# A change to a kernel

A Trainium2 kernel in raw Bass. Each change is traced through the code before it is run; then its result is given, and at the end why.

## The inputs

From the reference program:

~~~python
D_MODEL = 1024
BATCH = 1
SEQ = 1024
DEPTH = 1
DEC_BATCH = 8
DEC_SEQ = 1
PAST_LEN = 1024
PAGE_SIZE = 128
HEAD_DIM = 64
H_A = 8
KV_A = 2
G_A = H_A // KV_A
H_B = 8
WINDOW_A = 128
DILATIONS = ((128, 1), (512, 4), (2048, 16))
WINDOW_B = 2048
BLOCK = 128
BAND = 128
ROT_DIM = HEAD_DIM // 4
ROPE_THETA = 500000.0
Q_A = H_A * HEAD_DIM
K_A = KV_A * HEAD_DIM
Q_B = H_B * HEAD_DIM
D_MIX = Q_A + Q_B
D_IN = Q_A + 2 * K_A + 3 * Q_B
SPLITS = (Q_A, Q_A + K_A, Q_A + 2 * K_A, Q_A + 2 * K_A + Q_B, Q_A + 2 * K_A + 2 * Q_B)
PEER_HEADS = 8
PEER_QDIM = 256
N_KEYS = 128
N_EXPERTS = N_KEYS * N_KEYS
PEER_TOPK = 16
PEER_CHUNK = 128
EPS = 1e-6
kernel_name = 'hymba_swa_sink_dilated_peer_step'
_drawn_inputs = setup_inputs
def setup_inputs(seed: int = 0) -> dict:
    key = jax.random.key(seed)
    ks = jax.random.split(key, 17)
    nrm = lambda k, shape, scale: scale * jax.random.normal(k, shape, jnp.float32)
    w_a_buf = min(WINDOW_A, PAST_LEN)
    w_b_buf = min(WINDOW_B, PAST_LEN)
    return {
        'x_prompt': nrm(ks[0], (BATCH, SEQ, D_MODEL), 1.0),
        'x_sample': nrm(ks[1], (DEC_BATCH, DEC_SEQ, D_MODEL), 1.0),
        'cache_swa_kv': nrm(ks[2], (DEPTH, DEC_BATCH, w_a_buf, 2, KV_A, HEAD_DIM), 1.0),
        'cache_dil_kv': nrm(ks[3], (DEPTH, DEC_BATCH, w_b_buf, 2, H_B, HEAD_DIM), 1.0),
        'attn_norm': 1.0 + nrm(ks[4], (DEPTH, D_MODEL), 0.02),
        'w_in': nrm(ks[5], (DEPTH, D_MODEL, D_IN), D_MODEL ** -0.5),
        'sinks': nrm(ks[6], (DEPTH, H_A), 0.5),
        'out_norm_a': 1.0 + nrm(ks[7], (DEPTH, Q_A), 0.02),
        'out_norm_b': 1.0 + nrm(ks[8], (DEPTH, Q_B), 0.02),
        'w_out': nrm(ks[9], (DEPTH, D_MIX, D_MODEL), D_MIX ** -0.5),
        'ffn_norm': 1.0 + nrm(ks[10], (DEPTH, D_MODEL), 0.02),
        'peer_w_q': nrm(ks[11], (DEPTH, D_MODEL, PEER_HEADS * PEER_QDIM), D_MODEL ** -0.5),
        'peer_sub_keys': nrm(ks[12], (DEPTH, PEER_HEADS, 2, N_KEYS, PEER_QDIM // 2), (PEER_QDIM // 2) ** -0.5),
        'peer_u': nrm(ks[13], (DEPTH, N_EXPERTS, D_MODEL), D_MODEL ** -0.5),
        'peer_v': nrm(ks[14], (DEPTH, N_EXPERTS, D_MODEL), PEER_HEADS ** -0.5),
        'final_norm': 1.0 + nrm(ks[15], (D_MODEL,), 0.02),
    }
def setup_inputs(seed=0):
    import zlib
    import numpy as np
    out = dict(_drawn_inputs(seed))
    spreads = {}
    factors = {'sinks': 6.324,
     'out_norm_a': 10.429,
     'out_norm_b': 10.375,
     'ffn_norm': 10.481,
     'final_norm': 8.112}
    for name, (base, spread) in spreads.items():
        noise = np.random.default_rng([zlib.crc32(name.encode()), seed]).standard_normal(out[name].shape)
        drawn = base * np.exp(spread * noise) if base else spread * noise
        out[name] = jnp.asarray(drawn.astype(out[name].dtype))
    for name, factor in factors.items():
        out[name] = (out[name] * factor).astype(out[name].dtype)
    return out
~~~

## The kernel

This version passes the check below. Parts that the changes do not touch are left out, as marked.

~~~python
import math
from contextlib import ExitStack
import concourse.bass as bass
from concourse import mybir
F32 = mybir.dt.float32
U32 = mybir.dt.uint32
I32 = mybir.dt.int32
ALU = mybir.AluOpType
ACT = mybir.ActivationFunctionType
AX_X = mybir.AxisListType.X
P = 128
D = 1024
NT = 8
NS = 8
# ... lines 15 to 29 left out
GROUPS = ((0,), (1, 2), (3, 4), (5, 6), (7, SAMPLE))
ORDER = tuple(t for g in GROUPS for t in g)
OI = {t: i for i, t in enumerate(ORDER)}
RING = 7
ROWS = 3
# ... lines 35 to 38 left out
SLOT = {t: (i - 1) % SLOTS for t, i in OI.items()}
PLACE_IN_GROUP = {t: s for g in GROUPS for s, t in enumerate(g)}
GROUP_OF = {t: g for g, group in enumerate(GROUPS) for t in group}
PARTS = tuple((c, half) for c in CHUNKS for half in range(2))
EARLY = 1
# ... lines 44 to 47 left out
for _g in range(len(GROUPS)):
    if _g > EARLY:
# ... lines 50 to 57 left out
W_AT = {x: (b, i) for b in range(4) for i, x in enumerate(W_LOADS[b])}
# ... lines 59 to 64 left out
def projection_stages(g):
    out, later = [], []
    def ripe(now):
        for item in [x for x in later if x[0] <= now]:
            out.append(item[1])
# ... lines 70 to 73 left out
    for c, half in PARTS:
        if c == CHUNKS[0] and half:
            out += [("xm", g, 0), ("xr", g, 0)]
        for t in GROUPS[g]:
            out.append(("z", (c, half), t))
            now += 1
            ripe(now)
            if half:
                later.append((now + 1, ("ze", c, t)))
# ... lines 83 to 105 left out
def norm_stages(t):
    return [("n1", t, 0, 0, 0.0, 0.0), ("n2", t, 0, 1, 0.0, 3.0), ("n3", t, 0, 1, 0.0, 0.0),
# ... lines 108 to 116 left out
    return out + norm_stages(SAMPLE)
def output_stages(g):
    first = [[("o", t, 0, 0, 7.0, 0.0), ("o", t, 1, 0, 7.0, 0.0)] for t in GROUPS[g]]
    out = list(first[0])
    for i, t in enumerate(GROUPS[g]):
        after = first[i + 1] if i + 1 < len(first) else [None, None]
        out += [("ox", t, 0, 2, 0.0, 1.3), after[0], ("os", t, 0, 1, 0.0, 0.0), ("on", t, 0, 1, 0.0, 3.0), after[1],
                ("oh", t, 0, 0, 0.0, 1.4), ("ht", t, 0, 1, 3.2, 0.0), ("hv", t, 0, 1, 0.0, 0.0)]
    return [s for s in out if s]
def ranking_stages(g):
    group = GROUPS[g]
    wide = 3.3 if len(group) == 1 else 3.9
    keys = 0.4 * len(group)
    def scores(h):
        if g == 0:
            return [("q", 0, 2 * h, 0, 3.0, 0.0), ("qe", 0, 2 * h, 0, 0.0, 0.0), ("qt", 0, 2 * h, 0, 0.7, 0.0),
                    ("qc", 0, 2 * h, 0, 0.0, 0.0), ("k", 0, 2 * h + 1, 0, 0.9, 0.0), ("ke", 0, 2 * h + 1, 0, 0.0, 0.0)]
        out = []
        for i in (2 * h, 2 * h + 1):
            out += [("q", g, i, 0, wide, 0.0), ("qe", g, i, 1, 0.0, 0.0), ("k", g, i, 1, keys, 0.0),
                    ("ke", g, i, 1, 0.0, 0.0)]
        return out
    def ranks(h):
        out = []
        tiles = prompt_of(group)
        for t in tiles:
            out += [("r0", g, h, 0, 0.0, 3.3, t), ("r1", g, h, 0, 0.0, 2.2, t)]
        out += [("r2", g, h, 0, 0.0, 1.9, tiles), ("r3", g, h, 0, 0.0, 2.0, tiles)]
        return out + [("ge", g, h, 0, 0.0, 0.0), ("gd", g, h, 1, 0.0, 0.9)]
    out = scores(0)
    for h in range(HEADS):
        one, other = ranks(h), scores(h + 1) if h + 1 < HEADS else []
        while one or other:
            if len(one) >= len(other):
                out.append(one.pop(0))
            else:
                out.append(other.pop(0))
    return out
def base_of(g):
    out = projection_stages(g) if g != EARLY else []
    for t in prompt_of(GROUPS[g]):
# ... lines 158 to 164 stand in the diff
    PHASES += [(ranking_stages(_g - 1)[FIRST_HEAD if _g == 1 else 0:], base_of(_g)), (output_stages(_g),)]
PHASES.append((ranking_stages(LAST) + [(kind, 0, 0) for kind in ("sr0", "sr1", "sr2", "sr3", "sge", "sgd")],))
AHEAD = NT * P
PLACES = NT * P + NS + 8
def pick_u(p):
    if p < AHEAD:
        return ("f", p)
    if p < AHEAD + NS:
        return ("s", p - AHEAD)
    if p < NT * P + NS:
        return ("f", p - NS)
    return None
def tile_of(pick):
    return SAMPLE if pick[0] == "s" else pick[1] // P
def final_at(p):
    pick = pick_u(p)
    if pick is None:
        return None
    if pick[0] == "s":
        return SAMPLE if pick[1] == NS - 1 else None
    return pick[1] // P if pick[1] % P == P - 1 else None
def times_of(s):
    kind, a, b = s[:3]
    sample = SAMPLE in (a, b) if kind in ("ze", "z") else a == SAMPLE
    n = a + 1 if kind in ("s", "sm", "se", "p", "pe", "v") else 0
    first = n == 1
    group = GROUPS[a] if kind in ("q", "qe", "k", "ke", "ge", "gd") else ()
    if kind == "z":
        return (("PE", 1.9 if a[0] == "kva" else 3.6),)
    if kind == "ze":
        return (("ACT", 0.7),) + ((("DVE", 1.7),) if a != "vb" else ())
    if kind == "o":
        return (("PE", 7.2),)
    if kind == "r0":
        return (("DVE", 3.4),)
    return {
        "xq": (("ACT", 1.4),), "xg": (("DVE", 2.7),), "xm": (("PE", 2.6 * len(GROUPS[a] if kind == "xm" else ())),),
        "xr": (("DVE", 3.4),), "zt": (("PE", 0.5 if a == "kva" else 1.8),),
        "zv": (("ACT", 0.35 if a == "kva" else 0.65),),
        "s": (("PE", 0.8 if first else 0.6 + 0.25 * n),), "sm": (("DVE", 1.9 if first else 1.3 + 0.14 * n),),
        "se": (("ACT", 1.4 if first else 1.3 + 0.12 * n),), "p": (("PE", 0.9 if first else 0.8 + 0.4 * n),),
        "pe": (("ACT", 0.5 if first else 0.9 + 0.12 * n),), "v": (("PE", 0.7 if first else 0.7 + 0.3 * n),),
        "vd": (("DVE", 0.6),), "vo": (("ACT", 0.6),),
        "n1": (("ACT", 1.5),), "n2": (("DVE", 2.9),), "n3": (("ACT", 1.3),), "nt": (("PE", 3.3),), "ng": (("ACT", 2.4),),
        "ox": (("DVE", 1.35),), "os": (("ACT", 1.3),), "on": (("DVE", 2.9),), "oh": (("DVE", 1.4),),
# ... lines 210 to 212 left out
        "ke": (("ACT", 0.4),), "r1": (("DVE", 2.4),), "r2": (("DVE", 2.0),), "r3": (("DVE", 2.1),),
        "ge": (("ACT", 0.3),), "gd": (("DVE", 0.9),),
# ... lines 215 to 220 left out
def merged(queues):
# ... lines 222 to 227 left out
    while any(queues):
        i = max((i for i, q in enumerate(queues) if q), key=lambda i: -(1.0 - work(queues[i]) / total[i]) * spread[i])
        out.append(queues[i].pop(0))
# ... lines 231 to 233 left out
HOP = 0.15
def filled(first, second):
    taken = second.index(("z", ("kb", 1), GROUPS[EARLY][-1])) + 1
# ... lines 237 to 240 left out
    ends, free, next_ = ({}, {}), {}, [0, 0]
    def begin(i):
        n = next_[i]
        ready = max([ends[i][m] + HOP for m in known[i][n]], default=0.0)
        return max(ready, free.get(times_of(lines[i][n])[0][0], 0.0))
    while next_[0] < len(first) or next_[1] < len(second):
# ... lines 247 to 249 left out
        elif next_[1] < len(second):
            i = 1 if begin(1) + times_of(second[next_[1]])[0][1] <= begin(0) + SLACK else 0
            if first[next_[0]][0] == "n1" and next_[1] < taken:
# ... lines 253 to 255 left out
        for on, time in times_of(lines[i][n]):
            now = free[on] = max(now, free.get(on, 0.0)) + time
        ends[i][n] = now
        next_[i] += 1
        out.append(lines[i][n])
    return out
def places_in(stages):
    return {s[:3] + tuple(s[6:7]): n for n, s in enumerate(stages)}
def inputs_of(n, stages, places):
# ... lines 265 to 271 left out
        before = [m for m in range(n) if stages[m][0] == k]
        return before[-back:-back + 1] if back > 1 else before[-1:]
    two = 2 if kind in ("s", "sm", "p", "pe", "v", "vd") and a == 0 else 1
    early = kind in ("z", "zt") and GROUP_OF[b] == EARLY
    if kind == "z":
        return at("xg", b, 0) + last("ze") + ([] if early else last("sm") + last("ox"))
    if kind == "ze":
        return at("z", (a, 1), b) + last("zt") + at("xr", GROUP_OF[b], 0)
    if kind == "zt":
        if early:
            return at("ze", a, b) + last("zv")
        return at("ze", a, b) + items("zv", 2) + last("pe") + last("hv") + last("ng")
    if kind == "zv":
        return at("zt", a, b)
    if kind == "s":
        return (last("zv") + last("ze") if b == 0 else []) + items("sm", two) + items("vo", two) + last("ox")
# ... lines 288 to 301 left out
    if kind == "q":
        return last("hv") + last("ke") + last("vo")
# ... lines 304 to 310 left out
        return at("qe", a, b) if a else at("qc", a, b - 1)
    if kind == "ke":
        return at("k", a, b) + [m for m in range(n) if stages[m][0] == "r0"][-len(prompt_of(GROUPS[a])) - 1:-len(prompt_of(GROUPS[a]))]
    if kind == "r0":
        return at("ke", a, 2 * b + 1)
    if kind == "ge":
        return last("r1")
    if kind == "gd":
        return at("ge", a, b)
    return {
        "xq": last("nt") + (last("v") if a % 2 else []), "xg": at("xq", a, 0),
        "xm": last("xq") + (last("vo") if a != EARLY else []), "xr": last("xm"),
        "n1": last("vo") + last("so") + last("p"), "n2": last("n1"), "n3": last("n2"), "nt": last("n3") + last("pe"),
        "ng": last("nt"), "o": last("ng") + last("ox") + last("sm"), "ox": last("o"), "os": last("ox") + last("nt"),
        "on": last("os"), "oh": last("on"), "ht": last("oh") + last("ng") + last("hv"), "hv": last("ht"),
        "sin": last("v") + last("oh") + last("n3"), "ssc": last("smul") + last("sm"), "ssm": last("ssc"), "sse": last("ssm"),
        "ssd": last("sse"), "spr": last("ssd") + last("ng"), "spe": last("spr"), "spv": last("spe"), "sod": last("spv"),
        "sfo": last("sod"), "so": last("sfo"), "sr0": last("ke"), "sge": last("sr1"), "sgd": last("sge"),
    }.get(kind, [])
def weights_of(n):
    s = BASE[n]
    if s[0] == "z" and s[2] == GROUPS[GROUP_OF[s[2]]][0]:
        chunks = [("in", GROUP_OF[s[2]], s[1])]
    elif s[0] == "o" and s[1] == GROUPS[GROUP_OF[s[1]]][0]:
        chunks = [("out", GROUP_OF[s[1]], (s[2], half)) for half in range(2)]
    elif s[0] == "q" and s[2] % 2 == 0:
        chunks = [("q", s[1], s[2] // 2)]
    else:
        chunks = []
    out = []
    for chunk in chunks:
        if chunk in W_AT and W_AT[chunk][1]:
            b, i = W_AT[chunk]
            out.append(AT[user_of(W_LOADS[b][i - 1])])
    return out
def user_of(chunk):
    kind, g, part = chunk
    if kind == "in":
        return "z", part, GROUPS[max(g, EARLY)][-1]
    if kind == "out":
        return "o", GROUPS[g][-1], part[0]
    return "k", g, 2 * part + 1
BASE = [s for phase in PHASES for s in (filled(*phase) if phase[-1] == projection_stages(EARLY) else merged(phase))]
AT = places_in(BASE)
ENGINES = ("PE", "ACT", "DVE")
LINES = {"PE": ("weigh",), "ACT": ("gate", "diag", "seed", "final"), "DVE": ("weigh", "final", "dot")}
URGENT = {"gate": 0.4, "seed": 0.55, "diag": 0.5, "weigh": 0.6, "final": 0.7, "dot": 1.0}
PACE = 2.75
PE_BIAS = -1.0
RELOAD = 8.0
GATE_PE, GATE_DVE = 1.15, 1.45
DIAGS = 6
DMA8 = 2.55
POOL = 1.4
FETCH = 12.0
class Planner:
    def __init__(self):
        self.on_pe = {}
        self.order = {e: [] for e in ENGINES}
        self.free = dict.fromkeys(ENGINES, 0.0)
        self.parts = {e: [(n, i, time) for n, s in enumerate(BASE) for i, (on, time) in enumerate(times_of(s)) if on == e]
                      for e in ENGINES}
        self.inputs = [inputs_of(n, BASE, AT) for n in range(len(BASE))]
        self.weights = [weights_of(n) for n in range(len(BASE))]
        self.frees = [m for x in self.weights for m in x]
        self.base = dict.fromkeys(ENGINES, 0)
        self.part_end, self.begins = {}, {}
        self.given = {}
        for n, s in enumerate(BASE):
            if s[0] == "r3":
                self.given.update({(t, s[2]): n for t in s[6]})
            if s[0] == "gd":
                self.given.update({("g", t, s[2]): n for t in GROUPS[s[1]]})
            if s[0] == "sgd":
                self.given[SAMPLE, 0] = n
        self.picks = {(e, k): self.pick_line(e, k) for e in ENGINES for k in LINES[e]}
        self.pick = dict.fromkeys(self.picks, 0)
        self.ends = {}
        self.landed, self.sent, self.dma, self.pool = {}, 0, 0.0, 0.0
        self.gathers = [p for p in range(PLACES) if pick_u(p) is not None]
        self.others = []
        self.deadlines()
    def transfers_of(self, n):
        s = BASE[n]
        if s[0] == "ze" and s[1] in ("kb", "vb"):
# ... lines 396 to 402 stand in the diff
        return 0.0
    def deadlines(self):
        self.by = []
        cost = [sum(time for on, time in times_of(s) if on != "ACT") for s in BASE]
        marks = [(self.given[0, 0], 0)]
        for t in ORDER[1:]:
            p = [p for p in range(PLACES) if pick_u(p) is not None and tile_of(pick_u(p)) == t][0]
            for h in range(HEADS if t != SAMPLE else 1):
                n = self.given[t, h]
                if n > marks[-1][0]:
                    marks.append((n, max(p + TOPK * h - 10, 1)))
        total = [sum(cost[:n + 1]) for n, _ in marks]
        i = 0
        self.by = [0.0] * (marks[0][0] + 1)
        while i + 1 < len(marks):
            j = max(range(i + 1, len(marks)), key=lambda j: (total[j] - total[i]) / (marks[j][1] - marks[i][1]))
            done = 0.0
            for n in range(marks[i][0] + 1, marks[j][0] + 1):
                done += cost[n]
                self.by.append(marks[i][1] + (marks[j][1] - marks[i][1]) * done / (total[j] - total[i]))
            i = j
        self.by += [PLACES] * (len(BASE) - len(self.by))
        for n, p in marks[1:]:
            reach = {n: 0.0}
            for m in range(n, -1, -1):
                if m in reach:
                    own = sum(time + HOP for _, time in times_of(BASE[m]))
                    for k in self.inputs[m]:
                        reach[k] = max(reach.get(k, 0.0), reach[m] + own)
            for m, us in reach.items():
                self.by[m] = min(self.by[m], p - us / PACE)
    def pick_line(self, e, k):
        places = [p for p in range(PLACES) if pick_u(p) is not None]
        finals = [final_at(p) for p in places if final_at(p) is not None]
        if k == "dot":
            return [("dot", p, 1.31) for p in places]
        if k == "weigh":
            return [("weigh", p, 1.85 if e == "PE" else 1.36) for p in places]
        if k == "diag":
            return [("diag", p, 0.42) for p in places]
        if k == "gate":
            return [("gate", p, GATE_DVE) for p in places]
        if k == "seed":
            return [("seed", p, 0.42) for p in places if pick_u(p)[0] == "f"]
        return [(kind, t, time) for t in finals for kind, time in
                ((("fsq", 1.3),) if e == "ACT" else (("fsum", 1.4), ("fscale", 2.8), ("frows", 1.4)))]
    def ready_stage(self, e):
# ... lines 450 to 452 left out
        if i:
            return self.part_end[n, i - 1] + HOP if (n, i - 1) in self.part_end else None
        ready = 0.0
        for m in self.inputs[n]:
            key = (m, len(times_of(BASE[m])) - 1)
            if key not in self.part_end:
                return None
            ready = max(ready, self.part_end[key] + HOP)
        if BASE[n][0] == "sr0":
            ready += 9.0
        if BASE[n][0] in ("smul", "spv") and BASE[n][2] == 0:
            m = n - 1 if BASE[n][0] == "spv" or BASE[n][1] == 0 else AT["smul", BASE[n][1] - 1, 1]
            if BASE[n][0] == "spv" and BASE[n][1] == 0:
                m = AT["smul", NS - 1, 1]
            if BASE[n][0] == "spv" and BASE[n][1] > 0:
                m = AT["spv", BASE[n][1] - 1, 0]
            end = self.part_end.get((m, 0))
            if end is None:
                return None
            ready = max(ready, end + FETCH)
        if BASE[n][0] == "r3":
            for t in BASE[n][6]:
                if OI[t] >= SLOTS and ("fsum", ORDER[OI[t] - SLOTS]) not in self.ends:
                    return None
        for m in self.weights[n]:
            if (m, 0) not in self.part_end:
                return None
            ready = max(ready, self.part_end[m, 0] + 6.0)
        if BASE[n][0] == "ox":
            t = BASE[n][1]
            if t == SAMPLE:
                ready = max(ready, self.part_end[AT["n3", t, 0], 0] + FETCH)
            elif t >= ROWS:
                if ("frows", t - ROWS) not in self.ends:
                    return None
                ready = max(ready, self.ends["frows", t - ROWS] + 2 * FETCH)
        return ready
    def ready_pick(self, e, line):
        while self.pick[e, line] < len(self.picks[e, line]):
            kind, p, _ = self.picks[e, line][self.pick[e, line]]
            if kind == "dot":
                return self.landed.get(p)
            if kind == "gate":
                if ("dot", p) not in self.ends:
                    return None
                u = pick_u(p)
                n = self.given[("g", u[1] // P, u[1] % P // TOPK) if u[0] == "f" else (SAMPLE, 0)]
                at = self.part_end.get((n, len(times_of(BASE[n])) - 1))
                if self.on_pe[p] and u[0] == "f":
                    return max(self.ends["seed", p], self.ends["dot", p]) if ("seed", p) in self.ends else None
                return None if at is None else max(at, self.ends["dot", p])
            if kind == "seed":
                if p not in self.on_pe:
                    return None
                if not self.on_pe[p]:
                    self.pick[e, line] += 1
                    continue
                u = pick_u(p)
                n = self.given["g", u[1] // P, u[1] % P // TOPK]
                at = self.part_end.get((n, len(times_of(BASE[n])) - 1))
                older = [q for q in sorted(self.on_pe) if self.on_pe[q] and q < p][-DIAGS:1 - DIAGS]
                if older and len([q for q in self.on_pe if self.on_pe[q] and q < p]) >= DIAGS:
                    if ("weigh", older[0]) not in self.ends:
                        return None
                    at = None if at is None else max(at, self.ends["weigh", older[0]])
                return at
            if kind == "fsum":
                mine = [q for q in range(PLACES) if pick_u(q) is not None and tile_of(pick_u(q)) == p]
                if any(("weigh", q) not in self.ends for q in mine):
                    return None
                return max(self.ends["weigh", q] for q in mine)
            if kind == "fsq":
                return self.ends.get(("fsum", p))
            if kind == "fscale":
                return self.ends.get(("fsq", p))
            if kind == "frows":
                return self.ends.get(("fscale", p))
            gate = self.ends.get(("gate", p))
            if gate is None:
                return None
            if self.on_pe[p] != (e == "PE" or kind == "diag"):
                self.pick[e, line] += 1
                continue
            if kind == "diag":
                return gate
            if e == "PE":
                t = tile_of(pick_u(p))
                if OI[t] and ("fsum", ORDER[OI[t] - 1]) not in self.ends:
                    return None
                free = self.ends["fsum", ORDER[OI[t] - 1]] if OI[t] else 0.0
                return max(free, self.ends["diag", p]) if ("diag", p) in self.ends else None
            return gate
        return None
    def share(self, p, at):
        if pick_u(p)[0] == "s":
            self.on_pe[p] = True
            return
        waits = {"PE": 0.5, "DVE": 0.0}
        for q in range(max(p - RING, 0), p):
            if q in self.on_pe and ("weigh", q) not in self.ends:
                waits["PE" if self.on_pe[q] else "DVE"] += 1.85 if self.on_pe[q] else 1.36
        for q in range(p, min(p + RING, PLACES)):
            if pick_u(q) is not None and ("dot", q) not in self.ends and self.landed.get(q, at + 1.0) <= at:
                waits["DVE"] += 1.31
        for e in waits:
            waits[e] += max(self.free[e], at)
            for n, i, time in self.parts[e][self.base[e]:self.base[e] + 12]:
                if self.by[n] <= p:
                    waits[e] += time
        self.on_pe[p] = waits["PE"] + PE_BIAS <= waits["DVE"]
    def send(self):
        if self.sent == len(self.gathers):
            return False
        p = self.gathers[self.sent]
        ready = self.pool
        u = pick_u(p)
        need = (SAMPLE, 0) if u[0] == "s" else (u[1] // P, u[1] % P // TOPK)
        n = self.given[need]
        key = (n, len(times_of(BASE[n])) - 1)
        if key not in self.part_end:
            return False
        ready = max(ready, self.part_end[key] + (HOP if u[0] == "f" else 12.0))
        if self.sent < RING:
            if self.sent < len(HELD):
                last = AT["z", HELD[self.sent], GROUPS[EARLY][-1]]
                if (last, 0) not in self.part_end:
                    return False
                ready = max(ready, self.part_end[last, 0] + HOP)
        else:
            done = self.ends.get(("weigh", self.gathers[self.sent - RING]))
            if done is None:
# ... lines 584 to 591 stand in the diff
        self.dma = max(self.dma, ready + 1.3) + (DMA8 if u[0] == "f" else DMA8 + 1.33)
        self.landed[p] = self.dma + 1.6
        self.sent += 1
        return True
    def plan(self):
        while True:
            while self.send():
                pass
            best = None
            for e in ENGINES:
                stage = self.ready_stage(e)
                now = self.free[e]
                first = None
                if stage is not None:
                    n = self.parts[e][self.base[e]][0]
                    first = (max(now, stage), 0 if self.by[n] <= self.place() else 2, "stage")
                for line in LINES[e]:
                    pick = self.ready_pick(e, line)
                    if pick is not None:
                        other = (max(now, pick), URGENT[line], line)
                        first = other if first is None else min(first, other)
                if first is not None and (best is None or first[:2] < best[0][:2]):
                    best = (first, e)
            if best is None:
                break
            (at, _, what), e = best
            if what == "stage":
                n, i, time = self.parts[e][self.base[e]]
                self.base[e] += 1
                self.begins.setdefault(n, at)
                self.part_end[n, i] = self.free[e] = at + time
                if i + 1 == len(times_of(BASE[n])):
                    us = self.transfers_of(n) + 2.6 * self.frees.count(n)
                    if us:
                        self.others.append((at + time + 0.5, us))
                self.order[e].append(("stage", n))
            else:
                kind, p, time = self.picks[e, what][self.pick[e, what]]
                if kind == "dot":
                    self.share(p, at + time + GATE_PE)
                if kind == "gate" and self.on_pe[p] and pick_u(p)[0] == "f":
                    time = GATE_PE
                self.pick[e, what] += 1
                self.ends[kind, p] = at + time + HOP
                self.free[e] = at + time
                self.order[e].append((kind, p))
# ... lines 638 to 642 left out
    def engine_order(self, e):
        out, n = [], 0
        for kind, x in self.order[e]:
            if kind == "stage":
                out += [("stage", BASE[m]) for m in range(n, x + 1)]
                n = x + 1
            else:
                out.append((kind, x))
        return out + [("stage", s) for s in BASE[n:]]
    def in_time(self):
        at = [(self.part_end[n, len(times_of(s)) - 1], 0, n, ("stage", s)) for n, s in enumerate(BASE)]
        latest = 0.0
        for p in range(PLACES):
            latest = max(latest, self.ends.get(("dot", p), latest))
            at.append((latest, 1, p, ("place", p)))
        for t in ORDER:
            at.append((self.ends["frows", t], 2, t, ("final", t)))
            at.append((self.ends["frows", t] + RELOAD, 3, t, ("reload", t)))
# ... lines 661 to 665 left out
Z_ITEMS = [(s[1][0], s[2]) for s in BASE if s[0] == "z" and s[1][1]]
Z_PARTS = {s[1:3]: i + 1 for i, s in enumerate(s for s in BASE if s[0] == "z")}
ZI = {x: i for i, x in enumerate(Z_ITEMS)}
ZBUF = {x: i for i, x in enumerate(x for x in Z_ITEMS if x[0] != "vb" or x[1] == SAMPLE)}
ROPED = {x: i for i, x in enumerate(x for x in Z_ITEMS if x[0] != "vb")}
ZT = {x: i for i, x in enumerate(x for x in Z_ITEMS if x[0] != "vb" and x[1] != SAMPLE)}
R3 = [s for s in BASE if s[0] == "r3"]
RANKED = {(t, s[2]): i + 1 for i, s in enumerate(R3) for t in s[6]}
PICKS = [p for p in range(PLACES) if pick_u(p) is not None]
ENTRY = {p: i for i, p in enumerate(PICKS)}
PE_PLACES = [p for p in PICKS if ON_PE[p]]
PE_ORD = {p: i for i, p in enumerate(PE_PLACES)}
DVE_ORD = {p: i for i, p in enumerate(p for p in PICKS if not ON_PE[p])}
GATES = [s for s in BASE if s[0] == "gd"]
GATED = {(t, s[2]): i + 1 for i, s in enumerate(GATES) for t in prompt_of(GROUPS[s[1]])}
def pe_through(t):
    upto = [p for p in PE_PLACES if OI[tile_of(pick_u(p))] <= OI[t]]
    return len(upto), sum(tile_of(pick_u(p)) == t for p in upto)
def build(nc, x_all, xT_all, cache_swa, cache_dil, w_in, sinks, w_out, w_q, keys, peer_uv, ident, gain_cols,
          ffn_gain, final_gain, rope_cs, mask_b, mask_a, mask_sb, mask_sa, iota16, eye8, eye_tok, head_mask, h_rows,
          y_p, y_s, swa_p, dil_p, swa_s, dil_s):
    with ExitStack() as ctx:
# ... lines 688 to 696 left out
        def scratch(name, shape):
            return nc.dram_tensor(name, shape, F32, kind="Internal").ap()
# ... lines 699 to 785 left out
        xT_flat = {t: T[:, GROUP_OF[t] % 2, GROUPS[GROUP_OF[t]].index(t) * D:(GROUPS[GROUP_OF[t]].index(t) + 1) * D]
# ... lines 787 to 789 left out
        hT = [T[:, g % 2, 0:KD * width_of(group)].rearrange("p (k n) -> p k n", k=KD)
              for g, group in enumerate(GROUPS)]
        def squares_of(t):
            R = rows_of(t)
            if GROUP_OF[t] == EARLY:
                buf = hb[:, 2, :] if t == GROUPS[EARLY][0] else accs[:, 2, :]
                return buf.rearrange("p (k n) -> p k n", k=KD)
            buf = PTf if GROUPS[GROUP_OF[t]].index(t) % 2 and t != SAMPLE else S
# ... lines 798 to 802 left out
        def zbuf_of(c, t):
            return (early_zbuf if GROUP_OF[t] == EARLY else zbuf)[ZBUF[c, t] % 2]
        def sums_of(g, j):
            return (pA if g == EARLY else pM)[:, 2 * j:2 * j + 2]
        def turned_at(c, t):
            i = ZT[c, t] % 2
            return pM[:, :] if GROUP_OF[t] == EARLY else pT[:, 512 * i:512 * i + 512]
# ... lines 810 to 812 left out
        def queries_of(t):
            return hb[:, 2, :].rearrange("p (k n) -> p k n", k=KD) if t == GROUPS[EARLY][-1] else qT[:, t % 2, :, :]
        def held(part):
            return uv_ring[:, HELD.index(part), 0:4 * COLS[part[0]][1]]
# ... lines 817 to 946 left out
        def _(sp):
            def chunk_of(part):
                c, half = part
                w = COLS[c][1]
                c0 = KD * sum(COLS[x][1] for x in CHUNKS[:CHUNKS.index(c)]) + 4 * w * half
                return w_in[:, c0:c0 + 4 * w]
            def load_held(part):
                sp.dma_start(held(part), chunk_of(part)).then_inc(held_in[HELD.index(part)], 16)
            def load_weights(b, i):
                kind, g, part = W_LOADS[b][i]
                if i:
                    was, wg, wpart = W_LOADS[b][i - 1]
                    if was == "in":
                        sp.wait_ge(z_mm, Z_PARTS[wpart, GROUPS[max(wg, EARLY)][-1]])
                    elif was == "out":
                        sp.wait_ge(o_mm, 2 * OI[GROUPS[wg][-1]] + wpart[0] + 1)
# ... lines 963 to 976 left out
            for b in range(4):
                for i in range(len(W_LOADS[b]) - 1):
# ... lines 979 to 982 left out
                    next_load.setdefault(at, []).append((b, i + 1))
            def load_xT(t):
                sp.dma_start(xT_flat[t], xT_all[:, D * t:D * t + KD * rows_of(t)]).then_inc(xT_in[t], 16)
            def load_x(t):
                need(sp, y_out[t % ROWS], 16 * (t // ROWS))
                if t == GROUPS[EARLY][-1]:
                    sp.wait_ge(x_mm, EARLY + 1)
                sp.dma_start(accs[:, t % ROWS, :], x_all[t * P:(t + 1) * P, :]).then_inc(x_in[t % ROWS], 16)
            def load_sample_x():
                sp.wait_ge(n_s, OI[SAMPLE] + 1)
                sp.dma_start(s_x, x_all[NT * P:NT * P + NS, :]).then_inc(sx2_in, 16)
            def cache_copy(r):
                n = 1023 * D
                src = cache_dil[r:r + 1].rearrange("r s n -> r (s n)")[:, D:D + n]
                dst = dil_s[r:r + 1].rearrange("r s n -> r (s n)")[:, 0:n]
                sp.dma_start(dst.rearrange("r (a b) -> (r a) b", a=176),
                             src.rearrange("r (a b) -> (r a) b", a=176)).then_inc(cache_out, 16)
# ... lines 1000 to 1026 left out
            def store_x2():
                sp.wait_ge(o_x2, OI[SAMPLE] + 1)
                sp.dma_start(x2_scr, s_x).then_inc(x2_out, 16)
            def store_h():
                sp.wait_ge(o_h, OI[SAMPLE] + 1)
                sp.dma_start(h_scr, S[0:NS, 0:D]).then_inc(h_out, 16)
            def load_sample_acc():
                i = OI[SAMPLE]
# ... lines 1035 to 1037 left out
            def store_y(t):
                i = OI[t]
# ... lines 1040 to 1089 left out
                    sp.wait_ge(s_pv, r)
                else:
                    sp.wait_ge(s_mul, NS)
                for dst, src in cache_rows(s_v, r, 1):
                    sp.dma_start(dst, src).then_inc(sv_in, 16)
                sp.dma_start(s_vA, cache_swa[r:r + 1, :].rearrange("r (s n) -> (r s) n", n=256)[:, P:256])\
                  .then_inc(sv_in, 16)
            load_xT(0)
            load_held(("kva", 0))
            load_weights(0, 0)
            for dst, src in ((idn[:, :], ident), (gcol[:, :, :], gain_cols)):
                sp.dma_start(dst, src).then_inc(c_in, 16)
            load_weights(1, 0)
            load_weights(2, 0)
            sp.dma_start(rcs[:, :, :], rope_cs).then_inc(c_in, 16)
            for part in HELD[1:3]:
                load_held(part)
            for t in GROUPS[EARLY]:
                load_xT(t)
            for part in HELD[3:]:
                load_held(part)
            for dst, src in ((maskB[:, :], mask_b), (maskA[:, :], mask_a), (sink[:, :], sinks.broadcast_to([P, HEADS])),
                             (hgain[:, :], ffn_gain.broadcast_to([P, D])), (iota[:, :], iota16),
                             (e8[:, :, :], eye8), (tok8[:, :], eye_tok), (hrow[:, :], h_rows), (fgain[:, :], final_gain.broadcast_to([P, D]))):
                sp.dma_start(dst, src).then_inc(c2_in, 16)
            for r in range(NS):
                sp.dma_start(s_sink[r * 8:r * 8 + 8, :], sinks.rearrange("a h -> h a")).then_inc(c2_in, 16)
            load_weights(3, 0)
            load_xT(SAMPLE)
            copies = list(range(NS))
            for what, s in PLAN_SP:
                if what == "stage":
                    for b, i in next_load.get(s[:3], ()):
                        load_weights(b, i)
                    if s == BASE[AT["ke", LAST, 15]]:
                        sample_scores_out()
                    if s[0] == "sgd":
                        sample_picks_out()
                    if s[0] == "ze":
                        store_z(s[1], s[2])
                    elif s[0] == "s" and s[1] == 0 and s[2] % 2 == 0:
# ... lines 1131 to 1140 stand in the diff
                    elif s[0] == "oh" and s[1] == SAMPLE:
                        store_h()
                    elif s[0] == "n1" and 0 < s[1] < ROWS:
                        load_x(s[1])
                    elif s[0] == "n3" and s[1] == SAMPLE:
                        load_sample_x()
                    elif s[0] == "sin":
                        sample_in()
                        sample_keys(0)
                        sample_masks()
                    elif s[0] == "smul" and s[2] == 1:
                        if s[1] + 1 < NS:
                            sample_keys(s[1] + 1)
                        else:
                            sample_values(0)
                    elif s[0] == "spv" and s[1] + 1 < NS:
                        sample_values(s[1] + 1)
                    if s[0] == "o" and s[2] == 1 and s[1] == GROUPS[GROUP_OF[s[1]]][0] and 0 < GROUP_OF[s[1]] < LAST:
                        g = GROUP_OF[s[1]]
                        sp.wait_ge(q_mm, 16 * g)
                        for t in prompt_of(GROUPS[g + 1]):
                            load_xT(t)
                elif what == "final":
                    store_y(s)
                elif what == "reload":
                    if s + ROWS < SAMPLE:
                        load_x(s + ROWS)
# ... lines 1168 to 1175 stand in the diff
                sp.wait_ge(y_out[i], 16 * len(ORDER[i::ROWS]))
            for i in range(2):
                sp.wait_ge(zb_out[i], 16 * stores_of(i, Z_ITEMS[-1]))
        @block.gpsimd
        def _(pool):
            def ring_slot_free(entry):
                if entry < RING:
                    pool.wait_ge(z_mm, Z_PARTS[HELD[entry], GROUPS[EARLY][-1]])
                    return
                last = PICKS[entry - RING]
                if ON_PE[last]:
                    pool.wait_ge(v_pe, PE_ORD[last] + 1)
                else:
                    pool.wait_ge(v_dve, DVE_ORD[last] + 1)
            def fetch(entry, rows):
                ring_slot_free(entry)
                pool.indirect_dma_start(uv_ring[:, entry % RING, :], None, peer_uv, bass.IndirectOffsetOnAxis(rows, 0))\
                    .then_inc(uv_in[entry % RING], 16)
            def fetch_h(r, rows):
                if r < 2:
                    pool.wait_ge(f_sq, NT - 1)
                else:
                    pool.wait_ge(u_dot, NT * P + r - 1)
                pool.indirect_dma_start(hb[:, 2 * (r % 2), :], None, h_scr, bass.IndirectOffsetOnAxis(rows, 0))\
                    .then_inc(sh_in[r % 2], 16)
            def rows_at(pick):
                if pick[0] == "s":
                    return idxT[:, pick[1]:pick[1] + 1]
                col = pick[1] % P
                return idx[:, SLOT[pick[1] // P], col:col + 1]
            for p in PICKS:
                u = pick_u(p)
                if u == ("s", 0):
                    pool.wait_ge(sx_in, 32 * HEADS)
                    pool.wait_ge(h_out, 16)
                    pool.wait_ge(c2_in, 16 * (9 + NS))
                elif u[0] == "f" and u[1] % TOPK == 0:
                    pool.wait_ge(r_idx, RANKED[u[1] // P, u[1] % P // TOPK])
                fetch(ENTRY[p], rows_at(u))
                if u[0] == "s":
                    fetch_h(u[1], hrow[:, u[1]:u[1] + 1])
        @block.tensor
        def _(pe):
            seen = {"ze": 0, "zv": 0, "ox": 0, "hv": 0, "ng": 0, "ke": 0, "sm": 0, "pe": 0, "vo": 0}
            def z(part, t):
# ... lines 1221 to 1223 left out
                if g <= EARLY and part in HELD:
                    weights = held(part)
                else:
                    b, j = W_AT["in", 0 if g <= EARLY else g, part]
                    weights = wbuf[:, b, 0:4 * w]
                if t == GROUPS[g][0] and g != EARLY:
                    if g < EARLY and part in HELD:
                        pe.wait_ge(held_in[HELD.index(part)], 16)
# ... lines 1232 to 1236 left out
                if half == 0:
                    if c == CHUNKS[0]:
                        pe.wait_ge(x_g, ORDER.index(t) + 1)
                    need(pe, z_ev, i - 1)
                for k in range(4):
                    m = pe.matmul((acc if g == EARLY else pS)[0:R, 512 * (i % 2):512 * (i % 2) + w],
# ... lines 1243 to 1245 left out
            def square_sums(g):
                if g != EARLY:
                    need(pe, a_o, seen["vo"])
                for j, t in enumerate(GROUPS[g]):
                    R, n = rows_of(t), KD
                    pe.wait_ge(x_sq, OI[t] + 1)
# ... lines 1252 to 1255 left out
            def z_transposes(c, t):
# ... lines 1257 to 1260 left out
                if GROUP_OF[t] == EARLY:
# ... lines 1262 to 1271 left out
            def scores(t, a):
                A, p, par = 8 * t + a, a // 2, a % 2
                rows = slice(64 * par, 64 * par + 64)
                if a == 0:
                    pe.wait_ge(z_ev, seen["ze"])
# ... lines 1277 to 1335 left out
            def norm_transposes(t):
                R = rows_of(t)
                pe.wait_ge(n_s, OI[t] + 1)
# ... lines 1339 to 1342 left out
            def out_projection(t, half):
# ... lines 1344 to 1347 left out
                pe.wait_ge(n_T, OI[t] + 1)
                need(pe, o_x2, OI[t])
# ... lines 1350 to 1355 left out
            def h_transposes(t):
                R = rows_of(t)
                pe.wait_ge(o_h, OI[t] + 1)
                need(pe, n_T, seen["ng"])
                need(pe, h_T, OI[t])
# ... lines 1361 to 1444 left out
            def weigh(p):
# ... lines 1446 to 1449 left out
                if first:
                    if PE_ORD[p] == 0:
                        pe.wait_ge(z_ev, Z_UPTO[EARLY])
                    need(pe, f_acc, OI[t])
# ... lines 1454 to 1507 left out
        def _(act):
# ... lines 1509 to 1511 left out
            def square(t):
                act.wait_ge(xT_in[t], 16)
                if GROUP_OF[t] != EARLY:
# ... lines 1515 to 1518 left out
            def z_out(c, t):
                i, R, w = ZI[c, t], rows_of(t), COLS[c][1]
                src = (acc if GROUP_OF[t] == EARLY else pS)[0:R, 512 * (i % 2):512 * (i % 2) + w]
# ... lines 1522 to 1543 left out
            def z_transposed(c, t):
# ... lines 1545 to 1553 left out
                else:
                    half = 0 if c == "qa" else 4
                    if t > EARLY + 1:
# ... lines 1557 to 1607 left out
            def norm_scale(t):
                R = rows_of(t)
                act.wait_ge(n_sq, OI[t] + 1)
                act.wait_ge(n_rs, OI[t] + 1)
# ... lines 1612 to 1615 left out
            def norm_gain(t):
                g, R = GROUP_OF[t], rows_of(t)
                act.wait_ge(n_t, OI[t] + 1)
# ... lines 1619 to 1621 left out
            def out_squares(t):
                R = rows_of(t)
                act.wait_ge(o_x2, OI[t] + 1)
                need(act, n_t, seen["nt"])
                act.activation(S[0:R, 0:D], x2_of(t), ACT.Square, accum_out=ssh[0:R, 0:1]).then_inc(o_sq, 1)
            def h_transposed(t):
                g, R = GROUP_OF[t], rows_of(t)
                act.wait_ge(h_t, OI[t] + 1)
# ... lines 1630 to 1719 left out
            def final_squares(t):
                i, R = OI[t], rows_of(t)
# ... lines 1722 to 1724 left out
            for what, s in PLAN_OF["ACT"]:
# ... lines 1726 to 1731 left out
                elif kind == "ze":
# ... lines 1733 to 1741 left out
                elif kind == "n1":
# ... lines 1743 to 1755 left out
                elif kind == "ke" and s[1] == 0:
# ... lines 1757 to 1759 left out
                elif kind == "ke":
# ... lines 1761 to 1772 left out
        def _(dve):
            D_ = dve.drain
            seen = {"z": 0, "oh": 0, "ht": 0, "nt": 0, "v": 0}
# ... lines 1776 to 1794 left out
            def x_gain(t):
# ... lines 1796 to 1798 left out
                dve.wait_ge(x_sq, OI[t] + 1)
                gain = gcol[:, 0, :].unsqueeze(2).broadcast_to([P, KD, R])
                dve.tensor_tensor(xT[t], xT[t], gain, ALU.mult).then_inc(x_g, 1)
            def x_scale(g):
                dve.wait_ge(x_mm, g + 1)
                for j, t in enumerate(GROUPS[g]):
# ... lines 1805 to 1827 left out
            def maxima(t, a):
# ... lines 1829 to 1833 left out
                if a == 0:
                    need(dve, z_mm, seen["z"])
                    need(dve, n_t, seen["nt"])
                    need(dve, o_sq, seen["oh"])
# ... lines 1838 to 1865 left out
            def norm(t):
                R = rows_of(t)
                dve.wait_ge(n_sq, OI[t] + 1)
                rsqrt(rsn[0:R, :], ssn[0:R, :], 512, R, 2).then_inc(n_rs, 1)
            def residual(t):
# ... lines 1871 to 1875 left out
                dve.wait_ge(o_mm, 2 * (OI[t] + 1))
                dve.tensor_tensor(x2_of(t), x2_of(t), pS[0:R, :], ALU.add).then_inc(o_x2, 1)
            def h_scale(t):
                R = rows_of(t)
                dve.wait_ge(o_sq, OI[t] + 1)
# ... lines 1881 to 2058 left out
            def final_sum(t):
                i, R = OI[t], rows_of(t)
# ... lines 2061 to 2066 left out
            def final_scale(t):
                i, R = OI[t], rows_of(t)
                dve.wait_ge(f_sq, i + 1)
                rsqrt(rsf[0:R, :], ssf[0:R, :], D, R, 1)
            def final_rows(t):
                i, R = OI[t], rows_of(t)
# ... lines 2073 to 2077 left out
            of_picks = {"dot": dot, "weigh": weigh, "fsum": final_sum, "fscale": final_scale, "frows": final_rows}
            for what, s in PLAN_OF["DVE"]:
# ... lines 2080 to 2087 left out
                elif kind == "ze":
# ... lines 2089 to 2099 left out
                elif kind == "oh":
# ... lines 2101 to 2107 left out
                elif kind == "r3":
                    head_numbers(s[2], s[6])
                elif kind == "gd":
# ... lines 2111 to 2168 left out
def kernel(x_prompt, x_sample, cache_swa_kv, cache_dil_kv, attn_norm, w_in, sinks, out_norm_a, out_norm_b,
# ... lines 2170 to 2198 left out
    for name in _INS:
        a = np.ascontiguousarray(arrays[name])
        feeds[f"in_{name}"] = a
        args.append(nc.dram_tensor(f"in_{name}", a.shape, mybir.dt.from_np(a.dtype), kind="ExternalInput").ap())
    for name, shape in _OUTS:
        args.append(nc.dram_tensor(f"out_{name}", shape, F32, kind="ExternalOutput").ap())
# ... lines 2205 to 2210 left out
~~~

## The check

Each version is built for the chip and then run in the instruction-level simulator with its race detector on. The run must end, and the outputs must be finite and agree with the reference within bounds. A version can fail by a data race, a semaphore race, a deadlock, NaN or inf, wrong values, a read of memory that it has not written, or a refusal by the build. The simulator fills memory that was never written with NaN and refuses most reads of bytes that still belong to an earlier tile. The race detector takes semaphore waits and drains, with what follows from them, as order. Queue order serves between TensorE's matmuls and transposes, except in the row-tile case below; on another engine it does not order a compute instruction's write after an earlier compute instruction's read, whatever the distance. It also counts as data races, when nothing orders them, two engines on one PSUM bank and 32-partition quadrant, reads included; two matmuls from different row tiles of one tiling mode into one bank and quadrant; and two Pool instructions in which different Q7 cores both read or both write the same 16 partitions, the cores being counted from each operand's start partition. A wait on an engine's compute instruction covers its earlier compute instructions. Most reads of SBUF or PSUM bytes last written under another tensor's name are refused, padding included.

## Change 1, to the kernel above

~~~diff
--- before.py
+++ after.py
@@ -158,7 +158,7 @@
         out += attention_stages(t)
     return out + (sample_stages() if SAMPLE in GROUPS[g] else [])
 RANKING_0 = ranking_stages(0)
-FIRST_HEAD = [s[0] for s in RANKING_0].index("r3") + 1
+FIRST_HEAD = [s[0] for s in RANKING_0].index("gd") + 1
 PHASES = [(projection_stages(0),),
           (attention_stages(0) + output_stages(0) + RANKING_0[:FIRST_HEAD], projection_stages(EARLY))]
 for _g in range(1, len(GROUPS)):
@@ -396,7 +396,7 @@
             return 1.4 if s[1] == "vb" else 0.7
         if s[0] == "ht":
             return 1.4
-        if s[0] in ("n1", "oh") and s[1] == 0:
+        if s[0] in ("n1", "oh") and s[1] == 0 or s[:3] == ("ke", 0, 1):
             return 11.0
         if s[0] in ("smul", "spv"):
             return 0.9
@@ -584,8 +584,6 @@
                 return False
             ready = max(ready, done + HOP)
         self.pool = ready + POOL
-        if p % 40 == 20 and p < 80:
-            self.others.append((ready, 11.0))
         for job in sorted(j for j in self.others if j[0] <= ready):
             self.dma = max(self.dma, job[0]) + job[1]
             self.others.remove(job)
@@ -1131,10 +1129,12 @@
                         if s[2] == 4:
                             load_x(0)
                         cache_copy(copies.pop(0))
+                        if s[2] == 0:
+                            cache_copy(copies.pop(0))
                         if s[2] == 6:
                             sp.dma_start(swa_s[:, 0:127 * 256].rearrange("r (a b) -> r a b", a=16),
                                          cache_swa[:, 256:].rearrange("r (a b) -> r a b", a=16)).then_inc(cache_out, 16)
-                    elif s[0] in ("n1", "oh") and s[1] == 0:
+                    elif s[0] in ("n1", "oh") and s[1] == 0 or s[:3] == ("ke", 0, 1):
                         cache_copy(copies.pop(0))
                     elif s[0] == "ox" and s[1] == SAMPLE:
                         store_x2()
@@ -1168,8 +1168,7 @@
                     if s == NT - 2:
                         load_sample_acc()
                 else:
-                    if copies and s % 40 == 20:
-                        cache_copy(copies.pop(0))
+                    pass
             sp.wait_ge(cache_out, 16 * (NS + 3))
             sp.wait_ge(row_out, 16 * (NT + 1))
             for i in range(ROWS):
~~~

### Trace

1. Hunks in order.
- `FIRST_HEAD`: the cut of `RANKING_0` moves from just after the first "r3" to just after the first "gd". It touches BASE order and so every engine's plan.
- `transfers_of`: the 11.0 us DMA charge also applies to `("ke", 0, 1)`. Planner model only.
- `send`: the charge at places 20 and 60 goes. Planner model only.
- SP at "s" of tile 0: a second `cache_copy` when `s[2] == 0`, touching DRAM `cache_dil`, `dil_s` and semaphore `cache_out`.
- SP branch for "n1"/"oh": also taken at `("ke", 0, 1)`.
- SP place branch: the guarded `cache_copy` becomes `pass`.

2. Does every row still get copied exactly once? `copies = list(range(NS))` holds 8 rows.
- Before: "s" of tile 0 at heads 0, 2, 4, 6 gives 4, "n1" and "oh" give 2, and places 20 and 60 give 2. The total is 8, and the guard `if copies` stops place 100.
- After: "s" gives 4, plus one at head 0, making 5. "n1" and "oh" make 7, and `ke` makes 8.
- `ranking_stages(0)` builds `("k", 0, 2 * h + 1, ...)` followed by `("ke", 0, 2 * h + 1, ...)`, so `("ke", 0, 1)` occurs once, at h = 0.

No pop meets an empty list. The end wait `cache_out >= 16 * (NS + 3)` = 176 still matches 8 row copies plus the 3 others.

3. Is the new condition parsed as meant? `A and B or C` is (A and B) or C. The separate `if s == BASE[AT["ke", LAST, 15]]` has another group, so it does not meet this stage. The earlier elif arms ask for "ze" or "s", and neither catches "ke". The later arm `s[0] == "n1" and 0 < s[1] < ROWS` never applied to tile 0. The branch is reached once.

4. Can two copies back to back race? `cache_copy(0)` writes `dil_s[0:1]`, elements 0 to 1023*1024 - 1, and `cache_copy(1)` writes row 1. Both only read the input. The Trainium skill page "DMA: Bandwidth & Descriptors" says two DMAs are not ordered by sharing a queue. The bytes are disjoint, so no order is needed. Both increment `cache_out`, and the only printed wait on it asks for the full final count. Intermediate values are never used, so no sharing hazard arises. 1023*1024 = 1047552 = 176 * 5952, so the split is unchanged and legal.

5. What does the cut move? `scores(0)` gives indices 0 to 5. Then `ranks(0)` and `scores(1)`, six stages each, interleave:
- r0 at 6, q(2) at 7, r1 at 8, qe at 9, r2 at 10, qt at 11, r3 at 12
- qc at 13, ge at 14, k(3) at 15, gd at 16, ke(3) at 17

`FIRST_HEAD` goes from 13 to 17. The stages qc(0,2), ge(0,0), k(0,3) and gd(0,0) join the first list of phase 1. The phase for `_g == 1` takes `RANKING_0[17:]`, beginning with ke(0,3). Nothing is lost or repeated, and relative order inside the ranking is kept. The last trip, head 7, is unaffected.

6. Does a k whose ke lies in the next phase break anything? BASE is a concatenation, so ke(0,3) still follows k(0,3). Its inputs are `at("k", a, b)` plus an earlier r0. For g = 0 the slice is `[-2:-1]` over the r0 stages before n. If only r0(0) precedes it the slice is empty, otherwise it names an earlier stage. No forward reference arises. k(0,3) needs `at("qc", 0, 2)`, placed before it.

7. Do the moved stages collide with the early projection in memory? The early projection puts z in `acc`, its sums in `pA`, its turns in `pM`, and its squares in `hb[:, 2, :]` and `accs[:, 2, :]`. The bodies of ranking k, ge and gd are left out, so their destinations cannot be fixed. k(0,1), qt(0,2) and qe(0,2) already stood in this phase beside the same projection. For gd, the deciding lines are left out.

8. Could the earlier gd let a PE "weigh" be issued ahead of the early z parts? The first one does `pe.wait_ge(z_ev, Z_UPTO[EARLY])`, because `acc` holds early z results. If PE's queue had that wait before an early z, the run would deadlock.
- The planner's "weigh" on PE does not test this count. It needs "diag", then "gate", then "dot" and gd.
- Formerly gd followed all of phase 1 on DVE, including the DVE part of the early ze stages. Now it may precede some of them.

9. The times, then. Place 0 is sent after r3 and after the early z of `HELD[0]`. It lands at least 1.3 + 2.55 + 1.6 = 5.45 us later. The dot takes 1.31, and gate, diag and hops about 2 more, so the first PE weigh comes roughly 9 us after r3. The new 11 us charge at `ke(0,1)` enters `others` shortly before r3, after which the gather's `self.dma` starts later still.

In that span PE's base queue holds only k(3), about 0.9 us, and whatever early z is left. `filled` requires z of ("kb", 1) for the last early tile before n1. It places later z in the PE gaps of the norm, out and rank stages: n2, n3, on, oh and r0 to r3 come to over 20 us without PE work. A late z would have to remain more than 9 us past r3. The lines setting `SLACK` and `CHUNKS` are left out, so this margin is estimated and not proven.

10. Do the ring and SP plans stay consistent? `ring_slot_free` waits `z_mm` for the held part at entries below 7, mirrored in `send` by the `HELD` test. The SP place entries keep their order and simply do nothing. The accounting hunks alter no semaphore target. `GATED`, `RANKED` and `Z_PARTS` are computed from BASE, so their numbers move with the order. The dropped place copies carried no wait with them.

11. Forecast. The copy count closes at 8 and 176. The riskiest access is the first accumulating weigh into `acc` after the advanced gd. Data safety is closed by `pe.wait_ge(z_ev, Z_UPTO[EARLY])`, and the remaining exposure is a queue-order deadlock, which the landing time makes unlikely. A pass is the likelier result.

Verdict before the run: it passes the check (chance of passing: 77 in 100).

### Result

The version deadlocked.

~~~text
DeadlockException: Deadlock detected!
simulate(): machine quiescent with 5 timeline(s) still parked — deadlock:
  Core 0: PE waits for ACT, ACT waits for PE.
  Core 0: PE is stuck at I-5168 (EventSemaphore, just before kernel.py:1459): z_ev (Sem155) is 13 and must be >= 15. ACT I-10446 (Activation, kernel.py:1510) would add 1, but comes 2 instructions after I-10444, where ACT is stuck; 31 more instructions would add to it.
  Core 0: ACT is stuck at I-10444 (EventSemaphore, just before kernel.py:1510): z_mm (Sem154) is 28 and must be >= 29. PE I-5174 (Matmult, kernel.py:1241) would add 1, but comes 6 instructions after I-5168, where PE is stuck; 61 more instructions would add to it.
  Core 0: SP is stuck at I-132 (DMACopy, kernel.py:972): k_mm (Sem182) is 4 and must be >= 6. PE I-5265 (Matmult, kernel.py:1396) would add 2, but comes 74 instructions after I-5168, where PE is stuck; 69 more instructions would add to it.
  Core 0: PL is stuck at I-586 (RegisterMove, just before kernel.py:1191): z_mm (Sem154) is 28 and must be >= 30. PE I-5174 (Matmult, kernel.py:1241) would add 1, but comes 6 instructions after I-5168, where PE is stuck; 61 more instructions would add to it.
  Core 0: DVE is stuck at I-22603 (Drain, just before kernel.py:1820): z_ev (Sem155) is 13 and must be >= 14. ACT I-10446 (Activation, kernel.py:1510) would add 1, but comes 2 instructions after I-10444, where ACT is stuck; 31 more instructions would add to it.
~~~

## Trying a fix

Step 8 found it: PE's first weigh (z_ev 13, needs 15) precedes the matmul raising z_mm from 28 to 29, for which ACT waits; step 9's margin failed. The planner's PE "weigh" must require the last early "ze" evacuated, keeping the earlier gd.

~~~diff
--- before.py
+++ after.py
@@ -540,5 +540,10 @@
                 if OI[t] and ("fsum", ORDER[OI[t] - 1]) not in self.ends:
                     return None
-                free = self.ends["fsum", ORDER[OI[t] - 1]] if OI[t] else 0.0
+                last = AT["ze", CHUNKS[-1], GROUPS[EARLY][-1]]
+                if (last, 0) not in self.part_end:
+                    return None
+                free = self.part_end[last, 0] + HOP
+                if OI[t]:
+                    free = max(free, self.ends["fsum", ORDER[OI[t] - 1]])
                 return max(free, self.ends["diag", p]) if ("diag", p) in self.ends else None
             return gate
~~~

The planner can now place a PE weigh only after the ACT part of the last early "ze", which itself follows every early z, so the cycle cannot form. Base stages do not wait for the held weigh, and no semaphore target is edited. The remaining risk is a second fault from the earlier gd: DVE weighs and gates now overlap the early projection, and their bodies are left out. That risk looks smaller than the fault closed. Chance of passing: 82 in 100.

The patched version passed the check.

The pass confirms that the planned order no longer forms the cycle, and the check found no second fault from the earlier gd; why the left-out bodies are safe there cannot be read from the printed lines, and the patched version was not run on a chip. The patch cures the fault: the plan now demands what the first weigh's wait demands, and that emitted wait already kept every PE weigh behind the same point. "Base stages do not wait for the held weigh" is too wide: "r3" and "ox" can wait through "fsum" and "frows", but no early z does.

## Why change 1 failed

The rule, from the code and the message, is that a wait must not stand in its own queue ahead of work on which the increments it waits for depend. Before the change, ge(0,0) stood in the phase after the early projection, so every early "ze" copy preceded it on ACT. No gate could precede gd(0,0), which needs ge. Moving `FIRST_HEAD` to "gd" removed that order. A chip's PE would block likewise (not run).

The trace in hindsight. Step 8 named the exact hazard, and step 11 dropped it on step 9's estimate: "the landing time makes unlikely". Step 9 assumed that nearly all early z would fit into PE's gaps before a weigh was ready. Its sum was also wrong: n2, n3, on, oh and r0 to r3 come to 18.4 us, not over 20. Its list of PE's remaining work, "only k(3)" and early z, also left out the early "zt" stages, which run on PE too. Nor does the charge at `ke(0,1)` enter "shortly before r3": r0, r1 and r2 (7.8 us) come between, and with r3's own 2.1 us that 11 us charge by itself is about used up when place 0 can be sent, so unless earlier transfers still hold the modelled queue it adds little or no margin. A time margin cannot close an order that the planner does not enforce.

Step 8 looked for the old protection only in the DVE parts of "ze". The printed inputs show another, more direct one: "gd" takes `at("ge", a, b)`, and "ge" runs on ACT. Step 11 counted the `z_ev` wait as closing data safety, which it does, but that same wait is where PE parks.

Step 10's "alter no semaphore target" goes too far: the modelled transfer times reach `share` through `landed`, and its choice of engine can change the `v_pe` and `v_dve` counts that the ring waits for.

The recounts of copies (8, 176) and of the cut (13 to 17) hold.

To carry over. When a change lets an instruction move ahead of work that it used to follow, on its own engine or another, check that the planner models every wait the emitted code makes there; a wait absent from the plan is safe only by structural order, not by estimated time.
